# A change to a kernel

A Trainium2 kernel in Tile. Each change is traced through the code before it is run; then its result is given, and at the end why.

## The inputs

From the reference program:

~~~python
D_MODEL = 4096
BATCH = 1
SEQ = 256
DEPTH = 1
D_MIX = D_MODEL
D_POOL = D_MIX // 4
D_ATTN = D_MIX // 2
D_SSM = D_MIX - D_POOL - D_ATTN
POOL_WINDOWS = (2, 4, 8, 16)
N_POOL_GROUPS = len(POOL_WINDOWS)
POOL_GROUP = D_POOL // N_POOL_GROUPS
HEAD_DIM = 128
N_HEADS = D_ATTN // HEAD_DIM
Q_BLOCK = 128
SSM_GROUP = 16
N_SSM_GROUPS = D_SSM // SSM_GROUP
SSM_STATE = 64
D_IN = 2 * D_POOL + 4 * D_ATTN + 2 * D_SSM
EPS = 1e-6
kernel_name = "hybrid_pool_stickbreak_s5_parallel"
_SPLIT_SIZES = (D_POOL, D_POOL, D_ATTN, D_ATTN, D_ATTN, D_ATTN, D_SSM, D_SSM)
_SPLIT_OFFSETS = tuple(int(v) for v in np.cumsum(_SPLIT_SIZES)[:-1])
_drawn_inputs = setup_inputs
def setup_inputs(seed: int = 0) -> dict:
    key = jax.random.key(seed)
    ks = jax.random.split(key, 20)
    f32 = jnp.float32
    nrm = lambda k, shape, s: jax.random.normal(k, shape, f32) * s
    n_idx = jnp.arange(SSM_STATE, dtype=f32)
    return {
        "x": jax.random.normal(ks[0], (BATCH, SEQ, D_MODEL), f32),
        "ln_g": 1.0 + nrm(ks[1], (DEPTH, D_MODEL), 0.02),
        "w_in": nrm(ks[2], (DEPTH, D_MODEL, D_IN), D_MODEL ** -0.5),
        "w_pool": nrm(ks[3], (DEPTH, N_POOL_GROUPS, POOL_GROUP, POOL_GROUP), POOL_GROUP ** -0.5),
        "pool_scale": 1.0 + nrm(ks[4], (DEPTH, D_POOL), 0.1),
        "lam_re": -0.5 + nrm(ks[5], (DEPTH, N_SSM_GROUPS, SSM_STATE), 0.01),
        "lam_im": math.pi * n_idx + nrm(ks[6], (DEPTH, N_SSM_GROUPS, SSM_STATE), 0.01),
        "log_dt": jax.random.uniform(ks[7], (DEPTH, N_SSM_GROUPS), f32,
                                     math.log(1e-3), math.log(1e-1)),
        "b_re": nrm(ks[8], (DEPTH, N_SSM_GROUPS, SSM_STATE, SSM_GROUP), (2 * SSM_GROUP) ** -0.5),
        "b_im": nrm(ks[9], (DEPTH, N_SSM_GROUPS, SSM_STATE, SSM_GROUP), (2 * SSM_GROUP) ** -0.5),
        "c_re": nrm(ks[10], (DEPTH, N_SSM_GROUPS, SSM_GROUP, SSM_STATE), (2 * SSM_STATE) ** -0.5),
        "c_im": nrm(ks[11], (DEPTH, N_SSM_GROUPS, SSM_GROUP, SSM_STATE), (2 * SSM_STATE) ** -0.5),
        "d_skip": nrm(ks[12], (DEPTH, D_SSM), 1.0),
        "w_glu": nrm(ks[13], (DEPTH, D_SSM, 2 * D_SSM), D_SSM ** -0.5),
        "b_glu": nrm(ks[14], (DEPTH, 2 * D_SSM), 0.01),
        "branch_g": 1.0 + nrm(ks[15], (DEPTH, D_MIX), 0.02),
        "w_out": nrm(ks[16], (DEPTH, D_MIX, D_MODEL), (2 * DEPTH * D_MIX) ** -0.5),
        "final_g": 1.0 + nrm(ks[17], (D_MODEL,), 0.02),
    }
def setup_inputs(seed=0):
    import zlib
    import numpy as np
    out = dict(_drawn_inputs(seed))
    spreads = {}
    factors = {'ln_g': 4.689,
     'pool_scale': 2.977,
     'lam_re': 64.0,
     'lam_im': 41.112,
     'log_dt': 41.944,
     'b_re': 57.328,
     'b_im': 57.784,
     'c_re': 58.176,
     'c_im': 58.624,
     'b_glu': 29.004,
     'branch_g': 20.529,
     'final_g': 8.168}
    for name, (base, spread) in spreads.items():
        noise = np.random.default_rng([zlib.crc32(name.encode()), seed]).standard_normal(out[name].shape)
        drawn = base * np.exp(spread * noise) if base else spread * noise
        out[name] = __import__('jax').numpy.asarray(drawn.astype(out[name].dtype))
    for name, factor in factors.items():
        out[name] = (out[name] * factor).astype(out[name].dtype)
    return out
~~~

## The kernel

This version passes the check below. Parts that the changes do not touch are left out, as marked.

~~~python
import math
from collections import deque
from contextlib import ExitStack
import numpy as np
import concourse.bacc as bacc
import concourse.bass as bass
import concourse.tile as tile
from concourse import mybir
from concourse.bass_utils import run_bass_kernel_spmd
F32 = mybir.dt.float32
F32R = mybir.dt.float32r
BF16 = mybir.dt.bfloat16
I32 = mybir.dt.int32
AF = mybir.ActivationFunctionType
ALU = mybir.AluOpType
PSUM = bass.MemoryType.PSUM
P = 128
L = 256
D = 4096
KT = D // P
NU = 512
EPS = 1e-6
QS = 128.0 ** -0.5
WINDOWS = (2, 4, 8, 16)
G0 = 2.0 * math.sqrt(2.0 / math.pi)
MAGIC = 12582912.0
LOAD_AHEAD = 4
SPLIT_AHEAD = 2
HELD = 4
RING = 4
RING_OUT = 6
K4 = 6
T4 = 3
SEVEN = (4, 6, 7, 9, 11, 13)
WIDE = 2 * NU
WIDE_KINDS = ("w0", "w1", "w2", "w3")
WARM = 8
SQUARE_AT = (0, 1, 3, 4, 6, 7, 9, 10)
SSM_FROM = 30
SSM_RATE = 1.5
POOL_X, POOL_G, Q0, K0, V0, A_G, S_U, S_G = 0, 1024, 2048, 4096, 6144, 8192, 10240, 11264
IN_ORDER = (
    [("su", S_U + 512 * i) for i in range(2)]
    + [("px", POOL_X + 512 * i) for i in range(2)]
    + [("pg", POOL_G + 512 * i) for i in range(2)]
    + [("sg", S_G + 512 * i) for i in range(2)]
    + [("v", V0), ("q", Q0), ("k", K0)]
    + [("v", V0 + 512), ("q", Q0 + 512), ("k", K0 + 512)]
    + [("q", Q0 + 1024), ("k", K0 + 1024)]
)
LATE_AT = len(IN_ORDER) - 1
WIDE_IN = (
    (("v", V0 + 1024), ("v", V0 + 1536)),
    (("q", Q0 + 1536), ("k", K0 + 1536)),
    (("ag", A_G), ("ag", A_G + 512)),
    (("ag", A_G + 1024), ("ag", A_G + 1536)),
)
GLU_ORDER = (1024, 0, 1536, 512)
OUT_KT = list(range(0, 8)) + list(range(24, 32)) + list(range(8, 24))
OUT_FROM = 24 * 16 + 4 * 4
N_SUB = OUT_FROM + 8 * 16
def body(tc, a, out, ctx):
    nc = tc.nc
    V, S, T, G = nc.vector, nc.scalar, nc.tensor, nc.gpsimd
    ctx.enter_context(tc.manual_schedule(engines={mybir.EngineType.SP}))
    def side_dma(dst, src):
        d = S.dma_start(dst, src)
        tc.add_manual_dep(
            d.ins, state["gate"],
            mybir.DependencyInfo(mybir.DependencyClass.NoSync, mybir.DependencyReason.DATA),
            reason="after the first loads",
        )
    def pool(name, bufs=1, **kw):
        return ctx.enter_context(tc.tile_pool(name=name, bufs=bufs, **kw))
    cp = pool("const")
    xp = pool("xhl")
    wp = pool("stream")
    bp = pool("base")
    dp = pool("kept", space=bass.MemoryType.DRAM)
    psum_ctx = ExitStack()
    pm = psum_ctx.enter_context(tc.tile_pool(name="pmain", bufs=1, space=PSUM))
    pk = psum_ctx.enter_context(tc.tile_pool(name="pside", bufs=1, space=PSUM))
    mid_ctx, rx_ctx, wide_ctx = ExitStack(), ExitStack(), ExitStack()
    mp = mid_ctx.enter_context(tc.tile_pool(name="mid", bufs=1))
    def tt(o, x, y, op):
        V.tensor_tensor(o, x, y, op)
    def ts(o, x, s1, op0, s2=None, op1=None):
        if s2 is None:
            V.tensor_scalar(o, x, s1, None, op0)
        else:
            V.tensor_scalar(o, x, s1, s2, op0, op1)
    def stt(o, x, s, y, op0, op1):
        V.scalar_tensor_tensor(o, x, s, y, op0, op1)
    def act(o, x, f, **kw):
        return S.activation(o, x, f, **kw)
    ident = cp.tile([P, P], F32, name="ident")
    tneg = cp.tile([P, P], F32R, name="tneg")
    oneneg = cp.tile([P, P], F32R, name="oneneg")
    identb = cp.tile([P, P], BF16, name="identb")
    maskb = cp.tile([P, P], BF16, name="maskb")
    prm = cp.tile([P, 72], F32, name="prm")
    rtok = cp.tile([P, 2], F32, name="rtok")
    xt0 = mp.tile([P, 2, L], F32, tag="k4", bufs=K4, name="xt")
# ... lines 104 to 106 left out
    zeros = mp.tile([P, NU], BF16, tag="junk", bufs=1, name="zeros")
    V.memset(zeros, 0.0)
    idle = pk.tile([P, NU], F32, tag="ps", bufs=2, name="ps_i")
# ... lines 110 to 114 left out
    xhl = xp.tile([P, KT, 2, L], F32R, name="xhl")
    def rsqrt_mean(dst, ss, n, mean_over, tp, tag):
        m = tp.tile([P, n], F32, tag=tag, bufs=3, name="rs_m")
        t = tp.tile([P, n], F32, tag=tag, bufs=3, name="rs_t")
        ts(m, ss, 1.0 / mean_over, ALU.mult, EPS, ALU.add)
        act(t, m, AF.Ln)
        act(dst, t, AF.Exp, scale=-0.5)
        tt(t, dst, m, ALU.mult)
        stt(t, t, -0.5, dst, ALU.mult, ALU.mult)
        stt(dst, t, 1.5, dst, ALU.add, ALU.mult)
    wtiles, htiles = {}, {}
    def load_first():
        w = wp.tile([P, 2, NU], F32, tag="w", bufs=LOAD_AHEAD, name="w")
        nc.sync.dma_start(w[:, 0, :], a["ws"][0, :, 0, :])
        nc.sync.dma_start(xt0[:, 1, :], a["xT"][0, :, 1, :])
        nc.sync.dma_start(w[:, 1, :], a["ws"][0, :, 1, :])
        wtiles[0], xtiles[0] = w, xt0
    def load(i):
        ui, s, h = subs[i]
        kind, c, _ = units[ui]
        lent = i % (LOAD_AHEAD + 2) - LOAD_AHEAD
        if lent >= 0 and state["o"] is not None and kind == "out" and c < 3:
            w = state["o"][:, lent, 3 * WIDE:].rearrange("p (k n) -> p k n", k=2)
        elif lent >= 0 and state["lend"] and kind in ("w2", "w3"):
            w = mp.tile([P, 2, NU], F32, tag="u4", bufs=2, name="w")
        else:
            w = wp.tile([P, 2, NU], F32, tag="w", bufs=LOAD_AHEAD, name="w")
        nc.sync.dma_start(w, a["ws"][i])
        wtiles[i] = w
    def hi_lo(dst_hi, dst_lo, src):
        made = act(dst_hi, src, AF.Copy)
        tt(dst_lo, src, dst_hi.bitcast(F32), ALU.subtract)
        return made
    entries = [0]
    def ring():
        if state["rx"] is not None:
            n = entries[0]
            entries[0] += 1
            if n % RING_OUT >= RING:
                return [state["rx"].tile([P, WIDE], F32R, tag=k + "x", bufs=RING_OUT - RING, name=k) for k in ("hi", "lo")]
        return [wp.tile([P, WIDE], F32R, tag=k, bufs=RING, name=k) for k in ("hi", "lo")]
    def seven(i):
        ui, s, h = subs[i]
        return s in sevens_of(*units[ui][:2])
    def sevens_of(kind, c):
        return SEVEN[1:] if (kind, c) == ("out", 0) else SEVEN if kind == "out" or kind in WIDE_KINDS else ()
    def flat(w):
        return w.rearrange("p k n -> p (k n)")
    def split_seven(i):
        b, a = flat(wtiles.pop(i)), flat(wtiles.pop(i + 1))
        b11, b21, b12, b22 = b[:, 0:NU], b[:, NU:], a[:, 0:NU], a[:, NU:]
        t = [bp.tile([P, WIDE], F32, tag="t4", bufs=T4, name="t7") for _ in range(2)]
# ... lines 167 to 177 left out
    def split(i):
# ... lines 179 to 186 left out
        raw = ring()
        for n in (slice(0, NU), slice(NU, WIDE)) if i < 3 else (slice(0, WIDE),):
            made = hi_lo(raw[0][:, n], raw[1][:, n], w[:, n])
        if i == 12:
            state["gate"] = made.ins.name
        htiles[i] = raw
    def mm_seven(i, s, ps, pp, begin, end):
        raw, one, low, high = htiles.pop(i)
        left, right = slice(0, NU), slice(NU, WIDE)
        xa, xb, y = xhl[:, 2 * s], xhl[:, 2 * s + 1], state["s7"][s]
        lo_half, hi_half = slice(0, P), slice(P, L)
        for o, stat, pair, n, start, stop in (
            (pp[0], xa[:, :, lo_half], raw, left, begin, end),
            (ps[0][:, 0, :], xb[:, :, lo_half], raw, right, False, False),
            (ps[0][:, 1, :], y[:, 2], one, left, False, False),
            (pp[1], y[:, 0], low, left, begin, end),
            (pp[3], xa[:, :, hi_half], low, right, begin, end),
            (pp[2], y[:, 1], high, left, begin, end),
            (ps[1][:, 0, :], xb[:, :, hi_half], high, right, False, False),
        ):
            for k, (p, q) in enumerate(((0, 0), (0, 1), (1, 0))):
                T.matmul(o, stat[:, p, :], pair[q][:, n], start=start and k == 0, stop=stop and k == 2, skip_group_check=True)
    def join_seven(pp, o):
        e = [bp.tile([P, 2, NU], F32, tag="t4", bufs=T4, name="e7") for _ in range(2)]
        act(e[0][:, 0, :], pp[0], AF.Copy)
        tt(e[1][:, 0, :], e[0][:, 0, :], pp[2], ALU.add)
        tt(e[0][:, 1, :], e[1][:, 0, :], pp[1], ALU.add)
        tt(e[1][:, 0, :], e[1][:, 0, :], pp[3], ALU.add)
        tt(e[1][:, 1, :], e[1][:, 0, :], pp[1], ALU.add)
        if o is not None:
            for t in range(2):
                tt(o[:, t, :], o[:, t, :], e[t].rearrange("p h m -> p (h m)"), ALU.add)
        return e
    def row_sums(s, xa, xb):
        where = state["rows"]
        t = where.tile([P, 3, P], F32, tag="t", bufs=1, name="ts")
        tt(t[:, 0, :], xa[:, P:L], xb[:, P:L], ALU.add)
        tt(t[:, 1, :], t[:, 0, :], xa[:, 0:P], ALU.subtract)
        tt(t[:, 2, :], xb[:, 0:P], t[:, 1, :], ALU.subtract)
        y = where.tile([P, 3, 2, P], F32R, tag="y%d" % s, bufs=1, name="y7")
        hi_lo(y[:, :, 0, :], y[:, :, 1, :], t)
        state["s7"][s] = y
    def row_difference(xa):
        tt(xa[:, P:L], xa[:, 0:P], xa[:, P:L], ALU.subtract)
    def mm_tok(ps, stat, slots, pair, first, last, toks=(0, 1)):
        hi, lo = pair
        for t in toks:
            sl = slice(t * P, t * P + P)
            for kk, slot in enumerate(slots):
                n = slice(kk * NU, kk * NU + NU)
                begin, end = first and kk == 0, last and kk == 1
                T.matmul(ps[t], stat[:, slot, 0, sl], hi[:, n], start=begin, stop=False, skip_group_check=True)
                T.matmul(ps[t], stat[:, slot, 0, sl], lo[:, n], start=False, stop=False, skip_group_check=True)
                T.matmul(ps[t], stat[:, slot, 1, sl], hi[:, n], start=False, stop=end, skip_group_check=True)
    state = {"s7": {}, "rx": None, "po": None, "o": None, "held": False, "room": 0, "draining": False, "lend": False}
    xtiles = {}
    x_sums = cp.tile([P, 2, 8], F32, name="x_sums")
    def load_x(piece):
        xt = mp.tile([P, 2, L], F32, tag="k4", bufs=K4, name="xt")
        nc.sync.dma_start(xt, a["xT"][piece])
        xtiles[piece] = xt
    def split_x(kt):
        xt = xtiles[kt // 2][:, kt % 2, :]
        act(xhl[:, kt, 0, :], xt, AF.Copy, scale=ln_g[:, kt:kt + 1])
        stt(xhl[:, kt, 1, :], xt, ln_g[:, kt:kt + 1], xhl[:, kt, 0, :].bitcast(F32), ALU.mult, ALU.subtract)
    def load_again(s):
        xs = bp.tile([P, 2, L], F32, tag="t4", bufs=T4, name="xs")
        nc.sync.dma_start(xs, a["xT"][s])
        xtiles[s] = xs
    def sums_of_x(s):
        xs = xtiles.pop(s)
        for j in range(2):
            act(xs[:, j, :], xs[:, j, :], AF.Copy, scale=ln_g[:, 2 * s + j:2 * s + j + 1])
        row_sums(s, xs[:, 0, :], xs[:, 1, :])
        row_difference(xs[:, 0, :])
        hi_lo(xhl[:, 2 * s, 0, P:L], xhl[:, 2 * s, 1, P:L], xs[:, 0, P:L])
    def square_x(piece):
        xr = mp.tile([P, 2, NU], F32, tag="k4", bufs=K4, name="xsq")
        nc.sync.dma_start(xr, a["xr"][piece])
        square_sums(x_sums, xr, piece)
    def norm_x():
        s = cp.tile([P, 2], F32, name="s_x", tag="s_b", bufs=2)
        V.tensor_reduce(s, x_sums, mybir.AxisListType.X, ALU.add)
        rsqrt_mean(rtok, s, 2, D, cp, "rs")
    def log1pexp_parts(z, l):
        act(l, z, AF.Abs)
        act(l, l, AF.Exp, scale=-1.0)
        act(l, l, AF.Ln, bias=1.0)
    def sigmoid_of(z, s):
        log1pexp_parts(z, s)
        stt(s, z, 0.0, s, ALU.min, ALU.subtract)
        act(s, s, AF.Exp)
    def side_bank(name):
        if state["po"] is None:
            return pk.tile([P, 512], F32, tag="ps", bufs=2, name=name)
        state["turn"] = 1 - state["turn"]
        return wide_bank(state["side"] + state["turn"], name)[:, 0, :]
    def wide_bank(j, name):
        return state["po"].tile([P, 2, NU], F32, tag="b%d" % j, bufs=1, name=name)
    def transposed(y, emit):
        for h in range(2):
            ps = side_bank("ps_t")
            for c in range(2):
                for t in range(2):
                    T.transpose(ps[:, (c * 2 + t) * P:(c * 2 + t + 1) * P], y[:, t, (h * 2 + c) * P:(h * 2 + c + 1) * P], ident)
            for c in range(2):
                emit(h * 2 + c, ps[:, c * L:c * L + L])
            yield
    kept = [dp.tile([P, 4, L], F32, name="kept%d" % g) for g in range(6)]
    def keep(g):
        t = mp.tile([P, 4, L], F32, tag="k4", bufs=K4, name="yT")
        def emit(j, ps):
            kt = OUT_KT[4 * g + j]
            act(t[:, j, :], ps, AF.Copy, scale=branch_g[:, kt:kt + 1])
            if j == 3:
                G.dma_start(kept[g], t)
        return emit
    def place(g, t):
        for h in range(2):
            s = 2 * g + h
            if s in SEVEN[1:]:
                row_sums(s, t[:, 2 * h, :], t[:, 2 * h + 1, :])
                row_difference(t[:, 2 * h, :])
        hi_lo(xhl[:, 4 * g:4 * g + 4, 0, :], xhl[:, 4 * g:4 * g + 4, 1, :], t)
    def take_back(g):
        t = mp.tile([P, 4, L], F32, tag="k4", bufs=K4, name="yk")
        nc.sync.dma_start(t, kept[g])
        place(g, t)
    def put(g):
        t = mp.tile([P, 4, L], F32, tag="k4", bufs=K4, name="yT")
        def emit(j, ps):
            kt = OUT_KT[4 * g + j]
            act(t[:, j, :], ps, AF.Copy, scale=branch_g[:, kt:kt + 1])
            if j == 3:
                place(g, t)
        return emit
    def rows_again(s):
        t = bp.tile([P, 2, L], F32, tag="t4", bufs=T4, name="yk")
        G.dma_start(t, kept[s // 2][:, s % 2 * 2:s % 2 * 2 + 2, :])
        row_sums(s, t[:, 0, :], t[:, 1, :])
        row_difference(t[:, 0, :])
        hi_lo(xhl[:, 2 * s, 0, P:L], xhl[:, 2 * s, 1, P:L], t[:, 0, P:L])
    def square_sums(dst, y, n):
        junk = mp.tile([P, 512], BF16, tag="junk", bufs=1, name="junk")
        for t in range(2):
            act(junk, y[:, t, :], AF.Square, accum_out=dst[:, t, n:n + 1])
    def branch_norm(parts, width):
        r = cp.tile([P, 2], F32, name="r_b%d" % width, tag="r_b", bufs=3)
        s = cp.tile([P, 2], F32, name="s_b", tag="s_b", bufs=2)
        V.tensor_reduce(s, parts, mybir.AxisListType.X, ALU.add)
        rsqrt_mean(r, s, 2, width, cp, "rs")
        return r
    def gated(y, r, g1, g2=None):
        for t in range(2):
            stt(y[:, t, :], y[:, t, :], r[:, t:t + 1], g1[:, t, :], ALU.mult, ALU.mult)
        if g2 is not None:
            tt(y, y, g2, ALU.mult)
    pool_sums = cp.tile([P, 2, 2], F32, name="pool_sums")
    ypool = {}
    def pool_unit(u, px):
        yp = mp.tile([P, 2, NU], F32, tag="k4", bufs=K4, name="ypool")
        ypool[u] = yp
        for gg in range(2):
            g = 2 * u + gg
            band = ap.tile([P, 3 * P], F32, tag="band", bufs=1, name="band")
            side_dma(band, a["band"][g])
            wpl = ap.tile([P, 2, L], F32, tag="wpl", bufs=1, name="wpl")
            side_dma(wpl, a["wpl"][g])
            psc = ap.tile([P, L], F32, tag="psc", bufs=1, name="psc")
            side_dma(psc, a["psc"][g:g + 1, :].partition_broadcast(P))
            ps = pk.tile([P, 2, L], F32, tag="ps", bufs=2, name="ps_p")
            for c in range(2):
                cc = slice(gg * L + c * P, gg * L + c * P + P)
                T.matmul(ps[:, c, :], px[:, 0, cc], band[:, 0:L], start=c == 0, stop=False, skip_group_check=True)
                T.matmul(ps[:, c, P:L], px[:, 1, cc], band[:, L:L + P], start=False, stop=True, skip_group_check=True)
            yield
            pT = ap.tile([P, 2, L], F32, tag="pT", bufs=1, name="pT")
            act(pT, ps, AF.Copy)
            ps = pk.tile([P, 2, L], F32, tag="ps", bufs=2, name="ps_p2")
            for t in range(2):
                for c in range(2):
                    T.matmul(ps[:, t, :], pT[:, c, t * P:t * P + P], wpl[:, c, :], start=t == 0 and c == 0, stop=c == 1, skip_group_check=True)
            yield
            tt(yp[:, :, gg * L:gg * L + L], ps, psc.unsqueeze(1).broadcast_to([P, 2, L]), ALU.mult)
# ... lines 371 to 373 left out
    def pool_gate(u, z):
        sg = mp.tile([P, 2, NU], F32, tag="k4", bufs=K4, name="sgm")
        sigmoid_of(z, sg)
        yield
        if u == 0:
            state["r_pool"] = branch_norm(pool_sums, 1024)
        gated(ypool[u], state["r_pool"], z, sg)
        yield
        y = ypool.pop(u)
        yield from transposed(y, keep(u))
    u_parts = [mp.tile([P, 4, L], F32, tag="u4", bufs=2, name="uT") for n in range(2)]
    def uT(ct):
        return u_parts[ct // 4][:, ct % 4, :]
    glu, sgate = {}, {}
    def ssm_params(sp, k):
        raw = sp.tile([P, 3, 32], F32, name="raw")
        nc.sync.dma_start(raw, a["lam"])
        lre, lim, ldt = raw[:, 0, :], raw[:, 1, :], raw[:, 2, :]
        def tmp(n):
            return sp.tile([P, 32], F32, name=n, tag="sm_" + n)
# ... lines 394 to 398 left out
        e1 = sp.tile([P, 32], I32, name="e1")
        e2 = sp.tile([P, 32], I32, name="e2")
        def exact_exp(o, x):
            ts(r, x, 170.0, ALU.min, -170.0, ALU.max)
            ts(n1, r, 1.4426950408889634, ALU.mult, MAGIC, ALU.add)
            ts(n1, n1, MAGIC, ALU.subtract)
            stt(r, n1, -0.693359375, r, ALU.mult, ALU.add)
            stt(r, n1, 2.12194440054690583e-4, r, ALU.mult, ALU.add)
            ts(q, r, 1.0 / 5040.0, ALU.mult)
            for c in (1.0 / 720, 1.0 / 120, 1.0 / 24, 1.0 / 6, 0.5, 1.0):
                stt(q, q, c, r, ALU.add, ALU.mult)
            ts(q, q, 1.0, ALU.add)
            ts(n2, n1, 0.5, ALU.mult, MAGIC, ALU.add)
            ts(n2, n2, MAGIC, ALU.subtract)
            tt(n1, n1, n2, ALU.subtract)
            ts(e1, n1, 127.0, ALU.add, 8388608.0, ALU.mult)
            ts(e2, n2, 127.0, ALU.add, 8388608.0, ALU.mult)
            tt(q, q, e1.bitcast(F32), ALU.mult)
            tt(o, q, e2.bitcast(F32), ALU.mult)
# ... lines 418 to 425 left out
        tt(th, lim, dt, ALU.mult)
        ts(n1, th, 1.0 / math.pi, ALU.mult, MAGIC, ALU.add)
        ts(n1, n1, MAGIC, ALU.subtract)
        stt(r, n1, -3.140625, th, ALU.mult, ALU.add)
        stt(r, n1, -9.67502593994140625e-4, r, ALU.mult, ALU.add)
        stt(r, n1, -(math.pi - 3.140625 - 9.67502593994140625e-4), r, ALU.mult, ALU.add)
        ts(n2, n1, 0.5, ALU.mult, MAGIC, ALU.add)
        ts(n2, n2, MAGIC, ALU.subtract)
        stt(n1, n2, -2.0, n1, ALU.mult, ALU.add)
        tt(n1, n1, n1, ALU.mult)
        ts(n1, n1, -2.0, ALU.mult, 1.0, ALU.add)
        yield
        tt(w, r, r, ALU.mult)
        ts(q, w, 1.0 / math.factorial(13), ALU.mult)
        for c in (11, 9, 7, 5, 3):
            stt(q, q, (-1.0) ** ((c - 1) // 2) / math.factorial(c), w, ALU.add, ALU.mult)
        stt(q, q, 1.0, r, ALU.add, ALU.mult)
        e_re, e_im = k["pw"][:, 0, 0, :], k["pw"][:, 0, 1, :]
        tt(e_im, q, n1, ALU.mult)
        ts(q, w, -1.0 / math.factorial(14), ALU.mult)
        for c in (12, 10, 8, 6, 4, 2):
            stt(q, q, (-1.0) ** (c // 2) / math.factorial(c), w, ALU.add, ALU.mult)
        ts(q, q, 1.0, ALU.add)
        tt(e_re, q, n1, ALU.mult)
        yield
        f_re, f_im = k["f_re"], k["f_im"]
        tt(q, rho, e_re, ALU.mult)
        ts(q, q, 1.0, ALU.subtract)
        tt(w, rho, e_im, ALU.mult)
        tt(n1, lre, lre, ALU.mult)
# ... lines 456 to 480 left out
    def rotate(e, pw, m, ta, tb):
        n = e.shape[1]
        ta, tb = ta[:, :, :, 0:m], tb[:, :, :, 0:m]
        src = e[:, :, :, 0:m]
        tt(ta, src, pw[:, 0, :].unsqueeze(2).unsqueeze(3).broadcast_to([P, n, 2, m]), ALU.mult)
        tt(tb, src, pw[:, 1, :].unsqueeze(2).unsqueeze(3).broadcast_to([P, n, 2, m]), ALU.mult)
        tt(e[:, :, 0, m:2 * m], ta[:, :, 0, :], tb[:, :, 1, :], ALU.subtract)
        tt(e[:, :, 1, m:2 * m], ta[:, :, 1, :], tb[:, :, 0, :], ALU.add)
        yield
    def ssm(sp, wait_u):
        k = {
            "rho": sp.tile([P, 32], F32, name="rho"),
            "f_re": sp.tile([P, 32], F32, name="f_re"),
            "f_im": sp.tile([P, 32], F32, name="f_im"),
            "pw": sp.tile([P, 8, 2, 32], F32, name="pw"),
            "eb": sp.tile([P, 32, 2, 16], F32, name="eb"),
            "ta": sp.tile([P, 512], F32, name="ta"),
            "tb": sp.tile([P, 512], F32, name="tb"),
# ... lines 499 to 501 left out
        for ct in range(8):
# ... lines 503 to 505 left out
            cr = sp.tile([P, 4, 2, 32], F32, tag="cr", bufs=1, name="cr")
            side_dma(cr, a["cbd"][ct])
            cf = sp.tile([P, 4, 2, 32], F32, tag="cf", bufs=1, name="cf")
# ... lines 509 to 515 left out
            for half in range(2):
                et = sp.tile([P, 2, 2, L], F32, tag="et", name="et")
                g2 = slice(4 * ct + 2 * half, 4 * ct + 2 * half + 2)
                V.tensor_copy(et[:, :, :, 0:16], k["eb"][:, g2, :, :])
                for m in range(4, 8):
                    n = 1 << m
                    for j in range(2):
                        c, sn = (pw[:, m, x, 4 * ct + 2 * half + j:4 * ct + 2 * half + j + 1] for x in range(2))
                        tr = sp.tile([P, 2, P], F32, tag="zl"[j] + "g", bufs=1, name="tr")
# ... lines 525 to 528 left out
                u3 = sp.tile([96, 2, L], F32, tag="u3", bufs=1, name="u3")
# ... lines 530 to 533 left out
                b3 = sp.tile([96, 2, 2, P], F32, tag="b3", bufs=1, name="b3")
                side_dma(b3, a["bst"][2 * ct + half])
                u3r = sp.tile([96, 2, L], F32R, tag="u3r", bufs=1, name="u3r")
                b3r = sp.tile([96, 2, 2, P], F32R, tag="b3r", bufs=1, name="b3r")
# ... lines 538 to 542 left out
                for j in range(2):
                    pr = 4 * ct + 2 * half + j
                    ps = pk.tile([P, 2, L], F32, tag="ps", bufs=2, name="ps_bu")
# ... lines 546 to 553 left out
                    s = sp.tile([P, 2, L], F32, tag="s", bufs=4, name="s")
# ... lines 555 to 570 left out
            ps = pk.tile([P, 512], F32, tag="ps", bufs=2, name="ps_y")
# ... lines 572 to 575 left out
            y = sp.tile([P, L], F32, tag="yg", bufs=1, name="y")
            z = sp.tile([P, L], F32, tag="zg", bufs=1, name="z")
            l = sp.tile([P, L], F32, tag="lg", bufs=1, name="l")
            stt(y, uT(ct), d_skip[:, ct:ct + 1], ps[:, 0:L], ALU.mult, ALU.add)
            act(z, y, AF.Square)
            ts(z, z, 0.044715 * G0, ALU.mult, G0, ALU.add)
            tt(z, z, y, ALU.mult)
            sigmoid_of(z, l)
# ... lines 584 to 586 left out
    att_sums = cp.tile([P, 2, 4], F32, name="att_sums")
    def fetch(g, kinds):
        got = []
        for k in kinds:
            t = mp.tile([P, 4, L], F32, tag="k4", bufs=K4, name=k + "t")
            G.dma_start(t, far[k, g])
            got.append(t.rearrange("p (t c) m -> p t (c m)", t=2) if k == "v" else t)
        return got
    def attention(g, vt, qt, kt):
        ao = mp.tile([P, 2, NU], F32, tag="k4", bufs=K4, name="ao")
        for pair in range(2):
            while state["po"] is not None and state["room"] < 7 and not state["draining"]:
                yield
            if state["po"] is None:
                z = pk.tile([P, 4, L], F32, tag="pz", bufs=1, name="ps_z")
            else:
                z = wide_bank(state["side"], "ps_z").rearrange("p h (c m) -> p (h c) m", c=2)
            state["held"] = True
            z0, z1 = z[:, 0:2, :], z[:, 2, :].rearrange("p (c m) -> p c m", c=2)
            for j in range(2):
                h = 2 * pair + j
                T.matmul(z0[:, j, :], kt[:, h, 0:P], qt[:, h, :], start=j == 0, stop=False, skip_group_check=True)
                T.matmul(z1[:, j, :], kt[:, h, P:L], qt[:, h, P:L], start=j == 0, stop=False, skip_group_check=True)
            mb = maskb.unsqueeze(1).broadcast_to([P, 2, P])
            T.matmul(z0[:, :, 0:P], identb, mb, start=False, stop=False, skip_group_check=True)
            T.matmul(z1, identb, mb, start=False, stop=False, skip_group_check=True)
            yield
            zz = z[:, 0:3, :]
            l = apool.tile([P, 3, L], F32, tag="al", bufs=1, name="al")
            log1pexp_parts(zz, l)
            yield
            stt(l, zz, 0.0, l, ALU.max, ALU.add)
            hi = apool.tile([P, 3, L], F32R, tag="ah", bufs=1, name="ah")
            lo = apool.tile([P, 3, L], F32R, tag="ax", bufs=1, name="ax")
            act(hi, l, AF.Copy)
            tt(lo, l, hi.bitcast(F32), ALU.subtract)
            yield
            for part in (hi, lo):
                l1 = part[:, 2, :].rearrange("p (c m) -> p c m", c=2)
                T.matmul(z0, tneg, part[:, 0:2, :], start=False, stop=False, skip_group_check=True)
                T.matmul(z0[:, :, P:L], oneneg, l1, start=False, stop=part is lo, skip_group_check=True)
                T.matmul(z1, tneg, l1, start=False, stop=part is lo, skip_group_check=True)
            yield
            w = apool.tile([P, 3, L], F32, tag="al", bufs=1, name="aw")
            act(w, zz, AF.Exp)
            yield
            if state["po"] is None:
                po = pk.tile([P, 2, 2, P], F32, tag="ps", bufs=2, name="ps_av")
            else:
                po = wide_bank(state["side"] + 1, "ps_av")[:, 0, :].rearrange("p (t c m) -> p t c m", t=2, c=2)
            for j in range(2):
                hs = slice((2 * pair + j) * P, (2 * pair + j) * P + P)
                w1 = w[:, 2, j * P:j * P + P]
                T.matmul(po[:, 0, j, :], w[:, j, 0:P], vt[:, 0, hs], start=j == 0, stop=True, skip_group_check=True)
                T.matmul(po[:, 1, j, :], w[:, j, P:L], vt[:, 0, hs], start=False, stop=False, skip_group_check=True)
                T.matmul(po[:, 1, j, :], w1, vt[:, 1, hs], start=False, stop=True, skip_group_check=True)
            yield
            V.tensor_copy(ao[:, :, pair * L:pair * L + L], po.rearrange("p t c m -> p t (c m)"))
            state["held"] = False
            yield
        square_sums(att_sums, ao, g)
        aout[g] = dp.tile([P, 2, NU], F32, name="kept_a%d" % g)
        G.dma_start(aout[g], ao)
        yield
    def att_gate(u, z):
        sg = mp.tile([P, 2, NU], F32, tag="k4", bufs=K4, name="sgm")
        sigmoid_of(z, sg)
        tt(z, z, sg, ALU.mult)
        yield
        y = mp.tile([P, 2, NU], F32, tag="k4", bufs=K4, name="ya")
        G.dma_start(y, aout[u])
        if u == 0:
            state["r_att"] = branch_norm(att_sums, 2048)
        gated(y, state["r_att"], z)
        yield
        yield from transposed(y, (keep if u < 2 else put)(4 + u))
    cur = {}
    def times_r(z, src):
        for t in range(2):
            act(z[:, t, :], src[t], AF.Copy, scale=rtok[:, t:t + 1])
    def scaled(ps, name):
        z = mp.tile([P, 2, NU], F32, tag="k4", bufs=K4, name=name)
        times_r(z, ps)
        return z
    def scaled_wide(ps, e, h, name):
        z = scaled([ps[t][:, h, :] for t in range(2)], name)
        for t in range(2):
            stt(z[:, t, :], e[t][:, h, :], rtok[:, t:t + 1], z[:, t, :], ALU.mult, ALU.add)
        return z
    far = {}
    def away(kind, n, t):
        far[kind, n] = dp.tile([P, 4, L], F32, name="kept_%s%d" % (kind, n))
        G.dma_start(far[kind, n], t)
    def channels_away(kind, n, z):
        t = mp.tile([P, 4, L], F32, tag="k4", bufs=K4, name=kind + "t")
        yield from channels(z, t, QS if kind == "q" else 1.0)
        away(kind, n, t)
        yield
    def channels(z, dst, scale=1.0):
        for h in range(2):
            ps = side_bank("ps_c")
            for c in range(2):
                for t in range(2):
                    T.transpose(ps[:, (c * 2 + t) * P:(c * 2 + t + 1) * P], z[:, t, (h * 2 + c) * P:(h * 2 + c + 1) * P], ident)
            act(dst[:, 2 * h:2 * h + 2, :], ps.rearrange("p (c m) -> p c m", c=2), AF.Copy, scale=scale)
            yield
    def take_u(z, n):
        def gen():
            yield from channels(z, u_parts[n])
            u_done[0] = 4 * n + 4
        side_q.append(gen())
    ssm_q, side_q = deque(), deque()
    def pump(q, n):
        while q and n > 0:
            try:
                if next(q[0], "end") == "end":
                    q.popleft()
                    continue
            except StopIteration:
                q.popleft()
                continue
            n -= 1
    def drain(q):
        state["draining"] = True
        pump(q, 1 << 30)
        state["draining"] = False
    units = []
    for kind, c in IN_ORDER:
# ... lines 715 to 721 left out
    subs = []
    for ui, (kind, c, nk) in enumerate(units):
        for s in range(nk // 2):
            for h in range(2 if kind == "out" or kind in WIDE_KINDS else 1):
                subs.append((ui, s, h))
    assert len(subs) == N_SUB
# ... lines 728 to 732 left out
    ap = early_ctx.enter_context(tc.tile_pool(name="early", bufs=1))
    sp = ssm_ctx.enter_context(tc.tile_pool(name="ssm", bufs=1, side="right"))
    lp = None
    ep = None
    apool = None
    ssm_q.append(ssm(sp, lambda ct: ct < u_done[0]))
    glu_sums = cp.tile([P, 2, 2], F32, name="glu_sums")
    out_sums = cp.tile([P, 2, 4], F32, name="out_sums")
    def constants():
        nc.sync.dma_start(ident, a["cst"][0])
        for i, dst in ((1, tneg), (2, oneneg), (3, maskb)):
            raw = cp.tile([P, P], F32, name="raw", tag="rb", bufs=1)
            nc.sync.dma_start(raw, a["cst"][i])
            act(dst, raw, AF.Copy)
        V.tensor_copy(identb, ident)
    def start_att():
        nonlocal apool
        drain(side_q)
        early_ctx.close()
        apool = att_ctx.enter_context(tc.tile_pool(name="att", bufs=1, reuse_waits="tile"))
    def start_late():
        drain(ssm_q)
        ssm_ctx.close()
        state["rows"] = ctx.enter_context(tc.tile_pool(name="rows", bufs=1, side="right", reuse_waits="tile"))
    def start_wide():
        drain(side_q)
        psum_ctx.close()
        state["po"] = wide_ctx.enter_context(tc.tile_pool(name="pwide", bufs=1, space=PSUM, reuse_waits="tile"))
        state["turn"] = 0
    def start_rx():
        state["rx"] = rx_ctx.enter_context(tc.tile_pool(name="rx", bufs=1, side="right", reuse_waits="tile"))
        entries[0] = 0
    def start_glu():
        nonlocal lp
        rx_ctx.close()
        state["rx"] = None
        lp = late_ctx.enter_context(tc.tile_pool(name="late", bufs=1, side="right", reuse_waits="tile"))
    def start_end():
        nonlocal ep
        drain(side_q)
        att_ctx.close()
        mid_ctx.close()
        ep = end_ctx.enter_context(tc.tile_pool(name="end", bufs=1, side="right", reuse_waits="tile"))
        state["o"] = ep.tile([P, 2, D], F32, name="o")
    def start_bank(kind, c):
        first = {"w0": 2, "w1": 0, "w2": 0, "w3": 2}.get(kind, c % 2 * 2)
        state["side"] = 2 - first
        return [wide_bank(first + t, "pm") for t in range(2)]
    def products():
        p = [wide_bank(state["side"] + t, "p7") for t in range(2)]
        return [p[j // 2][:, j % 2, :] for j in range(4)]
    def load_rest(n):
        o = state["o"][:, :, n * WIDE:n * WIDE + WIDE]
        for h in range(2):
            G.dma_start(o[:, :, h * NU:h * NU + NU], a["xr"][2 * n + h])
        return o
    def load_fg(n):
        fg = ep.tile([P, WIDE], F32, tag="fg", bufs=1, name="fg")
        nc.sync.dma_start(fg.rearrange("p (h m) -> p h m", h=2), a["fg"][2 * n:2 * n + 2, :].partition_broadcast(P))
        return fg
    def finish(kind, c, n, ps):
        if kind == "su":
            if n == 0:
                state["ps0"] = ps
                return
            take_u(scaled(ps, "suz"), 1)
        elif kind == "px":
            side_q.append(pool_unit(n, scaled(ps, "px")))
        elif kind == "pg":
            side_q.append(pool_gate(n, scaled(ps, "pgz")))
        elif kind == "sg":
            z = scaled(ps, "sgz")
            sgate[n] = dp.tile([P, 2, NU], F32, name="kept_s%d" % n)
            def sgate_gen(z=z, n=n):
                sg = mp.tile([P, 2, NU], F32, tag="k4", bufs=K4, name="sgm")
                sigmoid_of(z, sg)
                yield
                tt(z, z, sg, ALU.mult)
                G.dma_start(sgate[n], z)
                yield
            side_q.append(sgate_gen())
        elif kind == "v":
            cur["v"] = scaled(ps, "vt")
        elif kind in ("q", "k"):
            if n == 2:
                side_q.append(channels_away(kind, n, scaled(ps, kind + "z")))
                return
            t = mp.tile([P, 4, L], F32, tag="k4", bufs=K4, name=kind + "t")
            side_q.append(channels(scaled(ps, kind + "z"), t, QS if kind == "q" else 1.0))
            cur[kind] = t
            if kind == "k":
                if apool is None:
                    start_att()
                side_q.append(attention(n, cur["v"], cur["q"], cur["k"]))
        elif kind == "glu":
            bias = lp.tile([P, NU], F32, tag="bias", bufs=1, name="bias")
            side_dma(bias, a["bgl"][n:n + 1, :].partition_broadcast(P))
            y = bp.tile([P, 2, NU], F32, tag="t4", bufs=T4, name="gl")
            for t in range(2):
                tt(y[:, t, :], ps[t], bias, ALU.add)
            if n % 2 == 0:
                def gate_gen(y=y):
                    sg = bp.tile([P, 2, NU], F32, tag="t4", bufs=T4, name="gs")
                    glu["sg"] = sg
                    sigmoid_of(y, sg)
                    yield
                side_q.append(gate_gen())
            else:
                def val_gen(y=y, n=n):
                    tt(y, y, glu.pop("sg"), ALU.mult)
                    yield
                    square_sums(glu_sums, y, n // 2)
                    yield
                    glu[n // 2] = y
                    if n == 3:
                        r = branch_norm(glu_sums, 1024)
                        for u in range(2):
                            yu, sg = glu.pop(u), sgs[u]
                            for t in range(2):
                                stt(sg[:, t, :], yu[:, t, :], r[:, t:t + 1], sg[:, t, :], ALU.mult, ALU.mult)
                            gates.append(transposed(sg, keep(2 + u)))
                        yield
                sgs = []
                if n == 3:
                    for u in range(2):
                        sgs.append(mp.tile([P, 2, NU], F32, tag="k4", bufs=K4, name="sgb"))
                        G.dma_start(sgs[u], sgate[u])
                side_q.append(val_gen())
        elif kind in WIDE_KINDS:
            e = state["joined"]
            parts = [(k, scaled_wide(ps, e, h, k + "z")) for h, (k, _) in enumerate(WIDE_IN[c])]
            for h, (k, z) in enumerate(parts):
                if k == "v":
                    away("v", 2 + h, z.rearrange("p t (c m) -> p (t c) m", m=L))
                elif k in ("q", "k"):
                    t = mp.tile([P, 4, L], F32, tag="u4", bufs=2, name=k + "t")
                    side_q.insert(h, channels(z, t, QS if k == "q" else 1.0))
                    cur[k] = t
                else:
                    gates.append(att_gate(2 * (c - 2) + h, z))
            if c == 0:
# ... lines 874 to 883 left out
    def split_glu():
        hhl = lp.tile([P, 8, 2, L], F32R, tag="h16", name="hhl")
        for n in range(2):
            hi_lo(hhl[:, 4 * n:4 * n + 4, 0, :], hhl[:, 4 * n:4 * n + 4, 1, :], u_parts[n])
        return hhl
    gates = []
    def gate_step(at, kind=None):
        if at in (-1, 0):
            for g in gates if kind != "w2" else ():
                next(g)
        elif at in (5, 7):
            for _ in gates[0]:
                pass
            gates.pop(0)
    loaded = split_to = 0
    hhl = None
    delayed = []
    for i, (ui, s, h) in enumerate(subs):
        kind, c, nk = units[ui]
        if ui == 1 and s == 0:
            constants()
        if ui == 1 and s in SQUARE_AT:
            square_x(SQUARE_AT.index(s))
        if ui == 1 and s == 12:
            with tc.high_priority():
                norm_x()
                take_u(scaled(state.pop("ps0"), "suz"), 0)
        wide = kind == "out" or kind in WIDE_KINDS
        at = 2 * s + h
        if s == 0 and h == 0:
            if ui == LATE_AT:
                start_late()
            if kind == "w0":
                start_wide()
                start_rx()
            if kind == "glu" and c == 0:
                start_glu()
                hhl = split_glu()
            if kind == "w2":
                drain(side_q)
                late_ctx.close()
# ... lines 925 to 928 left out
            elif kind == "glu":
                state["side"] = 0
                pair = wide_bank(2 + c % 2, "pm")
                ps = [pair[:, t, :] for t in range(2)]
            else:
                ps = [pm.tile([P, NU], F32, tag="c%d" % t, bufs=2, name="pm") for t in range(2)]
        if kind == "out" and (c > 0 and at == 0 or c == 0 and at == 14):
            if c == 0:
                start_end()
            state["o_n"] = load_rest(c)
        while loaded < min(len(subs), i + 1 + LOAD_AHEAD + (2 if state["o"] is not None or kind in ("w2", "w3") else 0)):
            if loaded == 0:
                load_first()
            else:
                if loaded < KT // 2:
                    load_x(loaded)
                load(loaded)
            loaded += 1
        while split_to < min(len(subs), i + 1 + SPLIT_AHEAD):
            split(split_to)
            split_to += 1
        if ui == LATE_AT:
            if s in SEVEN:
                load_again(s)
            if s - 1 in SEVEN:
                sums_of_x(s - 1)
        if kind == "w3" and s in (2, 4, 6, 8, 10, 12) and h == 0:
            take_back(s // 2 - 1)
        rows = hhl if kind == "glu" else xhl
        if seven(i):
            if h == 0:
                if s == sevens_of(kind, c)[0]:
                    assert not state["held"]
                    pp = products()
                mm_seven(i, s, ps, pp, s == sevens_of(kind, c)[0], s == SEVEN[-1])
                if s == SEVEN[-1]:
                    if kind == "out":
                        state["fg"] = load_fg(c)
                    state["joined"] = join_seven(pp, state["o_n"] if kind == "out" else None)
        else:
            pair = htiles.pop(i)
            late = i >= N_SUB - HELD
            into = [ps[t][:, h, :] for t in range(2)] if wide else ps
            mm_tok(into, rows, (2 * s, 2 * s + 1), pair, s == 0, s == nk // 2 - 1, (0,) if late else (0, 1))
            if late:
                delayed.append((s, h, pair))
        if s == nk // 2 - 1 and h == (1 if wide else 0):
            n = nth.get(kind, 0)
            nth[kind] = n + 1
            if (kind, n) != ("out", 3):
                finish(kind, c if kind in WIDE_KINDS else n, n, ps)
            if gates and wide:
                gate_step(-1)
        if kind == "out" and c == 0 and at == 11:
            rows_again(SEVEN[0])
        if not wide and (kind != "glu" or c < 3 or s < 2):
            state["room"] = 7
            pump(side_q, 3)
            if kind == "glu" and (c, s) == (3, 1):
                state["room"] = 0
                while state["held"]:
                    pump(side_q, 1)
        elif wide and gates and at < 31:
            gate_step(at, kind)
        elif wide and 1 <= at < 2 * SEVEN[0]:
            state["room"] = 2 * SEVEN[0] - at
            pump(side_q, 1)
            if at == 2 * SEVEN[0] - 1:
                state["room"] = 0
                while state["held"]:
                    pump(side_q, 1)
        if i >= SSM_FROM:
            want = (i - SSM_FROM) * SSM_RATE
            while ssm_steps[0] < want and ssm_q:
                pump(ssm_q, 1)
                ssm_steps[0] += 1
    o, last, fg = state["o"], state["o_n"], state["fg"]
    sums = cp.tile([P, 2, 2], F32, name="last_sums")
    for t in range(2):
        for h in range(2):
            cols = slice(h * NU, h * NU + NU)
            if t == 1:
                for s, h1, pair in delayed:
                    if h1 == h:
                        mm_tok([None, ps[1][:, h, :]], xhl, (2 * s, 2 * s + 1), pair, False, s == KT // 2 - 1, (1,))
            tt(last[:, t, cols], ps[t][:, h, :], last[:, t, cols], ALU.add)
            act(state["joined"][t][:, h, :], last[:, t, cols], AF.Square, accum_out=sums[:, t, h:h + 1])
        tt(out_sums[:, t, 3:4], sums[:, t, 0:1], sums[:, t, 1:2], ALU.add)
        r = cp.tile([P, 1], F32, name="r_out%d" % t)
        ss = cp.tile([P, 1], F32, name="ss_out%d" % t)
        V.tensor_reduce(ss, out_sums[:, t, :], mybir.AxisListType.X, ALU.add)
        rsqrt_mean(r, ss, 1, D, cp, "rs")
        rows = slice(t * P, t * P + P)
        for at, wide, eng in ((0, 512, V), (512, 512, S), (1024, 1024, V), (2048, 1024, S), (3072, 1024, V)):
            cs = slice(at, at + wide)
            if eng is S:
                act(o[:, t, cs], o[:, t, cs], AF.Copy, scale=r)
            elif at == 3072:
                stt(o[:, t, cs], o[:, t, cs], r, fg, ALU.mult, ALU.mult)
            else:
                ts(o[:, t, cs], o[:, t, cs], r, ALU.mult)
            nc.sync.dma_start(out[rows, cs], o[:, t, cs])
    end_ctx.close()
    rx_ctx.close()
    wide_ctx.close()
def layout(x, ln_g, w_in, w_pool, pool_scale, lam_re, lam_im, log_dt, b_re, b_im, c_re, c_im,
# ... lines 1035 to 1038 left out
    ws = np.empty((N_SUB, P, 2, NU), f)
    at = 0
    def put(w, cols, order):
        nonlocal at
        n = len(order) // 2
        v = w.reshape(-1, P, w.shape[1])[order, :, cols:cols + NU]
        ws[at:at + n] = v.reshape(n, 2, P, NU).transpose(0, 2, 1, 3)
        at += n
    def put_wide(w, order, blocks):
        nonlocal at
        rows = w.reshape(-1, P, w.shape[1])[order]
        for s in range(len(order) // 2):
            for b in blocks:
                ws[at] = rows[2 * s:2 * s + 2, :, b:b + NU].transpose(1, 0, 2)
                at += 1
    for kind, c in IN_ORDER:
        put(w_in, c, list(range(KT)))
# ... lines 1056 to 1060 left out
    for n in range(4):
        put_wide(w_out, OUT_KT, [n * WIDE, n * WIDE + NU])
    assert at == N_SUB
    i = np.arange(P)
    cst = np.zeros((4, P, P), f)
    cst[0] = np.eye(P, dtype=f)
    cst[1] = np.where(i[:, None] >= i[None, :], -1.0, 0.0)
    cst[2] = -1.0
    cst[3] = np.where(i[:, None] >= i[None, :], -1e38, 0.0)
    t = np.arange(L)
    band = np.zeros((4, P, 3 * P), f)
    for g, w in enumerate(WINDOWS):
        inside = (t[:, None] <= t[None, :]) & (t[:, None] > t[None, :] - w)
        m = np.where(inside, 1.0 / np.minimum(t + 1, w)[None, :], 0.0) - np.eye(L)
        band[g, :, 0:L] = m[0:P]
        band[g, :, L:] = m[P:, P:]
    prm = np.concatenate([
        np.asarray(ln_g)[0].reshape(32, P).T, np.asarray(branch_g)[0].reshape(32, P).T,
        np.asarray(d_skip)[0].reshape(8, P).T], axis=1).astype(f)
    def rows(v):
        return np.asarray(v).reshape(32, 2 * 64).T
    lam = np.stack([rows(np.asarray(lam_re)[0]), rows(np.asarray(lam_im)[0]),
                    rows(np.repeat(np.asarray(log_dt)[0][:, None], 64, axis=1))], axis=1).astype(f)
    bst = np.zeros((16, 3, 2, 16, 2, 2, 2, 64), f)
    cbd = np.zeros((8, 2, 64, 4, 2, 2, 16), f)
# ... lines 1086 to 1107 left out
def build(nc, arrays):
    a = {k: nc.dram_tensor("in_" + k, v.shape, mybir.dt.from_np(v.dtype), kind="ExternalInput").ap() for k, v in arrays.items()}
    out = nc.dram_tensor("out", (L, D), F32, kind="ExternalOutput").ap()
    with tile.TileContext(nc, schedule_with_timeline_sim=True) as tc:
        with ExitStack() as ctx:
            body(tc, a, out, ctx)
def kernel(**inputs):
    arrays = layout(**inputs)
    nc = bacc.Bacc("TRN2", target_bir_lowering=False, num_devices=1)
    build(nc, arrays)
    r = run_bass_kernel_spmd(nc, [{"in_" + k: v for k, v in arrays.items()}], core_ids=[0])
    return np.asarray(r.results[0]["out"]).reshape(1, L, D)
~~~

## The check

Each version is built for the chip and then run in the instruction-level simulator with its race detector on. The run must end, and the outputs must be finite and agree with the reference within bounds. A version can fail by a data race, a semaphore race, a deadlock, NaN or inf, wrong values, a read of memory that it has not written, or a refusal by the build. The simulator fills memory that was never written with NaN and refuses most reads of bytes that still belong to an earlier tile. Tile gives a tile its slot at its first write; tiles of one tag take their slots in the order in which the code first writes them, while other ready work may be reordered; a deadlock over slots is found when the kernel is built. The race detector takes semaphore waits and drains, with what follows from them, as order. Queue order serves between TensorE's matmuls and transposes, except in the row-tile case below; on another engine it does not order a compute instruction's write after an earlier compute instruction's read, whatever the distance. It also counts as data races, when nothing orders them, two engines on one PSUM bank and 32-partition quadrant, reads included; two matmuls from different row tiles of one tiling mode into one bank and quadrant; and two Pool instructions in which different Q7 cores both read or both write the same 16 partitions, the cores being counted from each operand's start partition. A wait on an engine's compute instruction covers its earlier compute instructions. Most reads of SBUF or PSUM bytes last written under another tensor's name are refused, padding included.

## Change 1, to the kernel above

~~~diff
--- before.py
+++ after.py
@@ -31,7 +31,7 @@
 RING_OUT = 6
 K4 = 6
 T4 = 3
-SEVEN = (4, 6, 7, 9, 11, 13)
+SEVEN = (4, 6, 7, 9, 10, 12, 13)
 WIDE = 2 * NU
 WIDE_KINDS = ("w0", "w1", "w2", "w3")
 WARM = 8
@@ -219,7 +219,7 @@
         return e
     def row_sums(s, xa, xb):
         where = state["rows"]
-        t = where.tile([P, 3, P], F32, tag="t", bufs=1, name="ts")
+        t = bp.tile([P, 3, P], F32, tag="t4", bufs=T4, name="ts")
         tt(t[:, 0, :], xa[:, P:L], xb[:, P:L], ALU.add)
         tt(t[:, 1, :], t[:, 0, :], xa[:, 0:P], ALU.subtract)
         tt(t[:, 2, :], xb[:, 0:P], t[:, 1, :], ALU.subtract)
@@ -775,7 +775,7 @@
         ep = end_ctx.enter_context(tc.tile_pool(name="end", bufs=1, side="right", reuse_waits="tile"))
         state["o"] = ep.tile([P, 2, D], F32, name="o")
     def start_bank(kind, c):
-        first = {"w0": 2, "w1": 0, "w2": 0, "w3": 2}.get(kind, c % 2 * 2)
+        first = {"w0": 2, "w1": 0, "w2": 2, "w3": 0}.get(kind, 2 - c % 2 * 2)
         state["side"] = 2 - first
         return [wide_bank(first + t, "pm") for t in range(2)]
     def products():
@@ -825,7 +825,7 @@
                     start_att()
                 side_q.append(attention(n, cur["v"], cur["q"], cur["k"]))
         elif kind == "glu":
-            bias = lp.tile([P, NU], F32, tag="bias", bufs=1, name="bias")
+            bias = bp.tile([P, NU], F32, tag="t4", bufs=T4, name="bias")
             side_dma(bias, a["bgl"][n:n + 1, :].partition_broadcast(P))
             y = bp.tile([P, 2, NU], F32, tag="t4", bufs=T4, name="gl")
             for t in range(2):
@@ -968,10 +968,15 @@
         else:
             pair = htiles.pop(i)
             late = i >= N_SUB - HELD
+            border = kind == "w2" and at < 2
             into = [ps[t][:, h, :] for t in range(2)] if wide else ps
-            mm_tok(into, rows, (2 * s, 2 * s + 1), pair, s == 0, s == nk // 2 - 1, (0,) if late else (0, 1))
-            if late:
+            mm_tok(into, rows, (2 * s, 2 * s + 1), pair, s == 0, s == nk // 2 - 1, (0,) if late or border else (0, 1))
+            if late or border:
                 delayed.append((s, h, pair))
+            if border and at == 1:
+                for s1, h1, pair in delayed:
+                    mm_tok([None, ps[1][:, h1, :]], rows, (2 * s1, 2 * s1 + 1), pair, s1 == 0, False, (1,))
+                delayed.clear()
         if s == nk // 2 - 1 and h == (1 if wide else 0):
             n = nth.get(kind, 0)
             nth[kind] = n + 1
~~~

### Trace

1. The hunks in order.
 - `SEVEN` goes from six to seven indices, (4, 6, 7, 9, 10, 12, 13). This alters the steps of `mm_seven`, `load_again`, `sums_of_x` and `place`, and the tags `y%d` of pool rows.
 - `row_sums`: scratch `ts` (1.5 KiB) moves from tag "t" of rows to tag "t4" of `bp`, which has T4 = 3 slots.
 - `start_bank`: w2, w3 and the out blocks exchange PSUM pairs b0/b1 and b2/b3.
 - glu `bias` (2 KiB) moves from `lp` tag "bias" to `bp` tag "t4".
 - Main loop: on w2's s = 0 the matmuls of token half 1 are postponed until at = 1.

2. Does the new SEVEN break a reader of xhl? In the LATE_AT unit, `sums_of_x(s - 1)` is called at step s, before that step's matmuls and after those of s - 1. At s = 10 it handles 9, at s = 11 it handles 10, and at s = 14 it handles 13. Slots 2s and 2s+1 have then had their last plain read. `state["s7"]` gets an entry for all seven.
 For out, `take_back(s // 2 - 1)` runs in w3 at s = 12 with g = 5. It covers steps 10 and 11, both already multiplied, and calls `row_sums(10)`. Steps 12 and 13 belong to g = 6, made by `put(6)` and finished by `gate_step` at 5 of out 0, where the first seven step is 6. Step 4 is remade by `rows_again(SEVEN[0])` at 11, after out 0 used it plainly at 8 and 9. Begin and stop use `sevens_of(...)[0]` and `SEVEN[-1]` = 13, so the group still opens and closes once. Closed.

3. Is there space? Rows loses 1.5 KiB and gains a `y7` of 3*2*128*4 = 3 KiB, net +1.5. Late loses 2 KiB of bias. So rows plus late falls by 0.5 KiB. In the end phase, mid (33 KiB) and att (9 KiB) are closed and `ep` takes 36. Against the former glu phase of mid + att + rows + late (33 + 9 + 19.5 + 18 = 79.5), end + rx + rows is 36 + 16 + 21 = 73. The shared pools are unchanged. No refusal follows.

4. Does `ts` in t4 starve? LATE_AT, s = 10: `load_again(10)` writes xs10 while xs9 lives, then ts9 is the third tile. ts9 is released after `hi_lo` into y9, and xs9 after its last read. At s = 12 comes xs12; at s = 13 xs13 and ts12 make three with xs12. Three suffice.
 `rows_again` needs yk and ts, two. `place` reads a k4 tile and adds one ts. The `t7` internals of `split_seven` are left out, but `split_seven` claims two t4 tiles, so ts can take the third or wait for them. Nothing printed makes a t7 wait on a ts that waits on it.

5. Banks. The last glu unit c = 3 uses `wide_bank(2 + c % 2, "pm")` = b3, and c = 2 used b2. With `first` = 2, w2's ps[0] is b2 and ps[1] is b3, so token half 1 must wait for the last glu result to be read out. The border code handles that. At at = 0 and 1 only toks (0,) run and the pairs go to `delayed`. At at = 1 both halves h1 = 0, 1 run for t = 1 with first = (s1 == 0) true. A wide bank is [P, 2, 512] fp32, 4 KiB, so each h has its own 2 KiB bank and its own start. By the Trainium skill's PSUM page `first_mm` clears only that bank's bits, so the two starts do not harm each other. `delayed.clear()` leaves the list empty for the tail. The two pairs kept alive fit the ring. `side` = 0 sends w2's products to b0/b1, after `drain(side_q)`. Closed.

6. `bias` in t4: how many tiles live at once in the glu phase? Each finish writes `bias` by DMA, then gl by `tt(y[:, t, :], ps[t], bias, ALU.add)`.
 - n = 0: bias0, gl0. `gate_gen` writes gs0; bias0 is free after two adds, gl0 after `sigmoid_of`. Peak three at most.
 - n = 1: gl0 still lives; bias1 and gl1 make three. bias1 goes after the adds and gs0 takes its slot; gs0 goes after `tt(y, y, glu.pop("sg"), ALU.mult)`. gl1 stays, stored by `glu[n // 2] = y` as glu[0].
 - n = 2: gl1, bias2, gl2: three. gs2 takes bias2's slot once the adds are done, and gl2 is released after the sigmoid. Live: gl1, gs2.
 - n = 3: bias3 takes the third slot. gl3 is next and finds none.

7. Can any of the three be released before gl3 is written? bias3 is read last by the adds that write gl3. gs2 is read last by the n = 3 product `tt(y, y, glu.pop("sg"), ALU.mult)`, whose y is gl3. gl1 is read last in `stt(sg[:, t, :], yu[:, t, :], r[:, t:t + 1], ...)`, where r = `branch_norm(glu_sums, 1024)` needs the square sums of gl3. All three depend on gl3, and gl3 waits for one of them: a cycle.

8. Could the pumping order avoid it? `side_q` is first in, first out, and the finish of unit 3 is traced before its own `val_gen`. If gs2 were written only after gl3, then gl1 and gl2 would be held with bias3 when gl3 is due. gl2 goes only after the sigmoid into gs2, which in tag order comes after gl3; that is a cycle too. Before the change gl1, gs2 and gl3 filled exactly three slots with bias in a tag of its own. The fourth simultaneous tile is new, and no reordering of ready work frees a slot, because tag order is code order.

9. Ranking. The bank exchange, the border postponement, the new seven steps and the space all close. The glu tag needs four live tiles (gl1, gs2, bias3, gl3) in T4 = 3 slots, on every schedule. The forecast is a deadlock over slots, found while the kernel is built, at the fourth glu unit.

Verdict before the run: it deadlocks (chance of passing: 4 in 100).

### Result

The version deadlocked.

~~~text
DeadlockException: Deadlock detected!
Tile hi_9061 (needed by I-9063, InstActivation from kernel.py::95) is waiting for a slot of tag 'hi' (without tag= or offset=, a tile's tag is its name) of pool 'stream' (bufs=4); all of that tag's slots are held by hi_8949, hi_8967, hi_9025, hi_9037.
Tile pm_9018 (needed by I-9047, InstMatmult from kernel.py::238) is waiting for a slot of tag 'b3' of pool 'pwide' (bufs=1); all of that tag's slots are held by pm_8910.
Tile gl_8985 (needed by I-8986, InstTensorTensor from kernel.py::86) is waiting for a slot of tag 't4' of pool 'base' (bufs=3); all of that tag's slots are held by bias_8983, gl_8787, gs_8904.
Tile w_9095 (needed by I-9096, InstDMACopy from kernel.py::142) is waiting for a slot of tag 'u4' of pool 'mid' (bufs=2); all of that tag's slots are held by w_9019, w_9021.
If the tiles on a line above must be live at the same time, raise bufs= for their tag or give some of them another tag.
  line 1122, in kernel: build(nc, arrays)
  line 1116, in build: with tile.TileContext(nc, schedule_with_timeline_sim=True) as tc:
~~~

## Trying a fix

Steps 6 and 7 found it: gl_8985 is gl3, stuck on 't4' behind bias_8983 (bias3), gl_8787 (gl1) and gs_8904 (gs2). The hi, b3 and u4 lines queue behind it. The moved `bias` needs a slot outside 't4'; 'k4' adds no space.

~~~diff
--- before.py
+++ after.py
@@ -826,5 +826,5 @@
                 side_q.append(attention(n, cur["v"], cur["q"], cur["k"]))
         elif kind == "glu":
-            bias = bp.tile([P, NU], F32, tag="t4", bufs=T4, name="bias")
+            bias = mp.tile([P, NU], F32, tag="k4", bufs=K4, name="bias")
             side_dma(bias, a["bgl"][n:n + 1, :].partition_broadcast(P))
             y = bp.tile([P, 2, NU], F32, tag="t4", bufs=T4, name="gl")
~~~

Tag t4 again holds only gl1, gs2 and gl3 at its peak. The 2 KiB bias fits a 4 KiB k4 slot, and mid stays open until `start_end`. New risk: at the first glu unit the attention tiles likely fill five of six k4 slots, leaving one; later units hold fewer, and the two sgb tiles come after bias3. The release of `attention(2)`'s tiles never needs bias. The border matmuls and seven-step scratch, not yet scheduled to the end, may still hide a fault. Chance of passing: 76 in 100.

The patched version passed the check.

The run confirms that `bias` fits tag `k4` beside the tiles of the glu phase; the patched version was not run on a chip. The patch cures the fault and gives up only the t4 placement, so `bias` may now wait for a k4 slot. The five-slot count rests on left-out lines. "holds only gl1, gs2 and gl3 at its peak" is too narrow: gl1, gl2 and gs2 also make three. No hunk ran alone.

## Why change 1 failed

The deciding rule, from the code and the message: a slot is freed only after its tile's last use, and a tile that waits while every holder's last use depends on it waits for ever. Before the change, `bias` had its own tag in `lp`, so the three slots of `t4` were enough.

On a chip. The build stops while the instructions are being ordered, so no program exists and nothing reaches a chip.

The trace in hindsight. The trace's verdict was right. Steps 6 and 7 decided it, naming the three holders and the waiter that the message prints.

Two sentences of the trace are too narrow or too broad, and neither changes the forecast. Step 4 says that `place` "adds one ts"; for g = 3 and g = 6 both steps are in `SEVEN[1:]`, so it makes two, one after the other in code order. Step 8 says that `side_q` is first in, first out; a wide unit can also put generators at the front with `side_q.insert(h, ...)`, while the glu units only append.

In step 5 the banks are right, and the message shows `pm_9018` waiting on b3, as "token half 1 must wait for the last glu result" leads one to expect.

Step 4 left the inside of `split_seven` open, and step 3's space sums rested partly on left-out lines. The patched version keeps the new `SEVEN`, the `ts` scratch in `t4`, the exchanged banks and the border code, so its pass settles those doubts for the check, for all of them together.

To carry over. When a tile moves into a tag with few slots, count the tiles of that tag alive at the worst unit, including those held across units in a dictionary, and ask whether every holder's last use depends on the tile that waits.
